# A change to a kernel

A Trainium2 kernel in raw Bass. Each change is traced through the code before it is run; then its result is given, and at the end why.

## The inputs

From the reference program:

~~~python
D_MODEL = 2048
BATCH = 1
SEQ = 256
DEPTH = 1
DEC_BATCH = 1
DEC_SEQ = 64
PAST_LEN = 512
CHUNK = 64
Q_BLOCK = 128
EPS = 1e-6
NEG_INF = -1e30
D_FF = 5632
DA_HEADS = 8
DA_HALF = 64
DA_HEAD_DIM = 2 * DA_HALF
DA_WIDTH = DA_HEADS * DA_HEAD_DIM
MLA_HEADS = 8
Q_LORA = 512
KV_LORA = 256
QK_NOPE = 128
QK_ROPE = 64
QK_HEAD = QK_NOPE + QK_ROPE
V_HEAD = 128
MLA_WIDTH = MLA_HEADS * V_HEAD
MIX_WIDTH = DA_WIDTH + MLA_WIDTH
IN_COLS = 3 * DA_WIDTH + Q_LORA + KV_LORA + QK_ROPE
ROPE_THETA = 10000.0
kernel_name = "hymba_diffattn_mla_macaron_stream"
_drawn_inputs = setup_inputs
def setup_inputs(seed: int = 0) -> dict:
    key = jax.random.key(seed)
    ks = jax.random.split(key, 32)
    f32 = jnp.float32
    L = DEPTH
    def nrm(k, shape, scale=1.0):
        return jax.random.normal(k, shape, f32) * scale
    def gain(k, n):
        return 1.0 + 0.05 * nrm(k, (L, n))
    return {
        "x_prompt": nrm(ks[0], (BATCH, SEQ, D_MODEL)),
        "x_sample": nrm(ks[1], (DEC_BATCH, DEC_SEQ, D_MODEL)),
        "cache_da_k": nrm(ks[2], (L, DEC_BATCH, PAST_LEN, DA_HEADS, DA_HEAD_DIM)),
        "cache_da_v": nrm(ks[3], (L, DEC_BATCH, PAST_LEN, DA_HEADS, DA_HEAD_DIM)),
        "cache_mla_ckv": nrm(ks[4], (L, DEC_BATCH, PAST_LEN, KV_LORA)),
        "cache_mla_krope": nrm(ks[5], (L, DEC_BATCH, PAST_LEN, QK_ROPE)),
        "ffn1_norm": gain(ks[6], D_MODEL),
        "ffn1_w_gate": nrm(ks[7], (L, D_MODEL, D_FF), D_MODEL ** -0.5),
        "ffn1_w_up": nrm(ks[8], (L, D_MODEL, D_FF), D_MODEL ** -0.5),
        "ffn1_w_down": nrm(ks[9], (L, D_FF, D_MODEL), D_FF ** -0.5),
        "mix_norm": gain(ks[10], D_MODEL),
        "w_in": nrm(ks[11], (L, D_MODEL, IN_COLS), D_MODEL ** -0.5),
        "da_lambda_q1": nrm(ks[12], (L, DA_HALF), 0.1),
        "da_lambda_k1": nrm(ks[13], (L, DA_HALF), 0.1),
        "da_lambda_q2": nrm(ks[14], (L, DA_HALF), 0.1),
        "da_lambda_k2": nrm(ks[15], (L, DA_HALF), 0.1),
        "da_subln": gain(ks[16], DA_HEAD_DIM),
        "mla_q_norm": gain(ks[17], Q_LORA),
        "mla_w_uq": nrm(ks[18], (L, Q_LORA, MLA_HEADS * QK_HEAD), Q_LORA ** -0.5),
        "mla_kv_norm": gain(ks[19], KV_LORA),
        "mla_w_ukv": nrm(ks[20], (L, KV_LORA, MLA_HEADS * (QK_NOPE + V_HEAD)), KV_LORA ** -0.5),
        "w_out": nrm(ks[21], (L, MIX_WIDTH, D_MODEL), MIX_WIDTH ** -0.5),
        "ffn2_norm": gain(ks[22], D_MODEL),
        "ffn2_w_gate": nrm(ks[23], (L, D_MODEL, D_FF), D_MODEL ** -0.5),
        "ffn2_w_up": nrm(ks[24], (L, D_MODEL, D_FF), D_MODEL ** -0.5),
        "ffn2_w_down": nrm(ks[25], (L, D_FF, D_MODEL), D_FF ** -0.5),
        "final_norm": 1.0 + 0.05 * nrm(ks[26], (D_MODEL,)),
    }
def setup_inputs(seed=0):
    import zlib
    import numpy as np
    out = dict(_drawn_inputs(seed))
    spreads = {}
    factors = {'cache_mla_krope': 2.711, 'da_lambda_q2': 8.0, 'mla_q_norm': 8.0, 'ffn2_norm': 3.25}
    for name, (base, spread) in spreads.items():
        noise = np.random.default_rng([zlib.crc32(name.encode()), seed]).standard_normal(out[name].shape)
        drawn = base * np.exp(spread * noise) if base else spread * noise
        out[name] = jnp.asarray(drawn.astype(out[name].dtype))
    for name, factor in factors.items():
        out[name] = (out[name] * factor).astype(out[name].dtype)
    return out
~~~

## The kernel

This version passes the check below. Parts that the changes do not touch are left out, as marked.

~~~python
from contextlib import ExitStack
import numpy as np
import concourse.bass as bass
from concourse import mybir
F32 = mybir.dt.float32
F32R = mybir.dt.float32r
ALU = mybir.AluOpType
ACT = mybir.ActivationFunctionType
AX_X = mybir.AxisListType.X
P = 128
D = 2048
KT = D // P
# ... lines 13 to 30 left out
EPS = 1e-6
# ... lines 32 to 51 left out
U_OA2 = U_UQ + 3
U_UKV = (U_OA2 + 2, U_OA2 + 4)
U_OA3 = (U_OA2 + 3, U_OA2 + 5)
U_OB = U_OA2 + 6
U_F2 = U_OB + 8
U_END = U_F2 + FFN_UNITS
GR_Z = FFN_GROUPS
GR_OA = GR_Z + 8
GR_UQ = GR_OA + 2
GR_ROPE = GR_UQ + 3
GR_OA2 = GR_ROPE + 1
GR_OA3 = GR_OA2 + 1
GR_OB = GR_OA3 + 1
GR_F2 = GR_OB + 8
H_STEPS = PARTS - 1 + 4
Z_COLS = [0, 1024, 2048, 512, 1536, 2560, 3072, 3584]
Z_WIDTH = [UC] * 7 + [KVL + ROPE]
Z_TILE = [3, 0, 1, 2]
W_ALL = 15488
X_TOK, S_ROWS, S_LROWS = 0, 11904, 12032
F_GS, F_H, F_SQ, F_ACC, F_V, F_T = 6144, 7424, 8704, 9984, 11264, 11584
D_QT, D_KT, D_VTOK, D_CKT, D_CV, D_P, D_AT, D_P3, D_CST, D_O0 = (
    0, 1280, 2560, 4096, 6144, 8192, 11008, 12032, 12160, 14208)
D_VT, D_KTOK, D_O1, D_QD = D_CST, D_P, D_P, D_CST + 1280
M_QN, M_QR, M_KN, M_WUV, M_VM, M_KR, M_P, M_AT = 0, 2560, 3840, 5120, 7168, 10752, 11584, 12992
M_CQ, M_CKV, M_KRAW, M_SQ, M_V, M_Y, M_T, M_CTOK = 0, 3840, 4480, 4800, 6080, 6400, 6720, 11584
M_QABS, M_QRD = 14400, 14976
M_SQ2, M_CCT, M_CCKV, M_CKR, M_RT = 7168, 8704, 9728, 12608, 13120
M_WUKT, M_OLAT = M_P, M_AT + 768
M_CNEW, M_CTNEW = 8192, 8320
JOB_HB = 9
J_UKT, J_K, J_QABS, J_V = (0, 1), (2, 3, 5, 6), 4, (7, 8)
PW, DPW = 1344, 1408
PH = SEQ + P
# ... lines 86 to 92 stand in the diff
          ffn2_norm, ffn2_gate, ffn2_up, ffn2_down, final_norm, table,
          y_prompt, y_sample, k_prompt, v_prompt, ckv_prompt, kr_prompt,
          k_sample, v_sample, ckv_sample, kr_sample):
    ctx = ExitStack()
    with ctx:
        def sb(name, shape, dt):
            return ctx.enter_context(nc.sbuf_tensor(name, shape, dt))
        def sem(name):
            return ctx.enter_context(nc.semaphore(name))
        xT = sb("xT", [P, KT, T], F32)
        mov_hi = sb("mov_hi", [P, KT, T], F32R)
        mov_lo = sb("mov_lo", [P, KT, T], F32R)
        raw = sb("raw", [P, RAW_SLOTS, UK * UC], F32)
        w_hi = sb("w_hi", [P, SPLIT_SLOTS, UK * UC], F32R)
        w_lo = sb("w_lo", [P, SPLIT_SLOTS, UK * UC], F32R)
        h_hi = sb("h_hi", [P, 2 * NTOK], F32R)
        h_lo = sb("h_lo", [P, 2 * NTOK], F32R)
        work = sb("work", [P, W_ALL], F32)
        tab = sb("tab", [P, C_ALL], F32)
        ones = sb("ones", [P, P], F32)
        gains = sb("gains", [P, G_ALL], F32)
# ... lines 114 to 120 stand in the diff
        ident = tab[:, C_ID:C_ID + P]
        id_in = sem("id_in")
        tab_in = sem("tab_in")
        gains_first = sem("gains_first")
        gains_in = sem("gains_in")
        gains_turned = sem("gains_turned")
        gains_set = sem("gains_set")
        lam_in = sem("lam_in")
        x_first = [sem(f"x_first{t}") for t in range(3)]
        x_in = [sem(f"x_in{q}") for q in range(4)]
        first_in = [sem(f"first_in{k}") for k in range(UK - 1)]
        raw_in = [sem(f"raw_in{i}") for i in range(RAW_SLOTS)]
        ck_in = sem("ck_in")
        cv_in = sem("cv_in")
        cc_in = sem("cc_in")
        wuv_in = sem("wuv_in")
        first_hi = sem("first_hi")
        first_lo = sem("first_lo")
        hi_done = sem("hi_done")
        lo_done = sem("lo_done")
        unit_used = sem("unit_used")
        drained = sem("drained")
        x_padded = sem("x_padded")
        x_turned = sem("x_turned")
        x_copied = sem("x_copied")
        x_hi = sem("x_hi")
        x_lo = sem("x_lo")
        x_sums = sem("x_sums")
        x_mean = sem("x_mean")
        x_root = sem("x_root")
        x_spread = sem("x_spread")
        x_rstd = sem("x_rstd")
        mov_hi_done = sem("mov_hi_done")
        mov_lo_done = sem("mov_lo_done")
# ... lines 155 to 171 left out
        scores_ready = sem("scores_ready")
        biased = sem("biased")
        max_ready = sem("max_ready")
        exp_done = sem("exp_done")
        rows_ready = sem("rows_ready")
        prompt_ready = sem("prompt_ready")
        at_ready = sem("at_ready")
        at_copied = sem("at_copied")
        fill_ready = sem("fill_ready")
        fill_drained = sem("fill_drained")
        pad_zero = sem("pad_zero")
        olat_ready = sem("olat_ready")
        olat_copied = sem("olat_copied")
        o_ready = sem("o_ready")
        o_split = sem("o_split")
        o_copied = sem("o_copied")
        o_hi_done = sem("o_hi_done")
        o_lo_done = sem("o_lo_done")
        lam_sq = sem("lam_sq")
        lam_sum = sem("lam_sum")
        lam_exp = sem("lam_exp")
        lam_ready = sem("lam_ready")
        n_sq = sem("n_sq")
        n_folded = sem("n_folded")
        n_sum = sem("n_sum")
        n_mean = sem("n_mean")
        n_root = sem("n_root")
        n_out = sem("n_out")
        n_hi = sem("n_hi")
        n_lo = sem("n_lo")
        swap_ready = sem("swap_ready")
        roped = sem("roped")
        c_ready = sem("c_ready")
        k_stored = sem("k_stored")
        v_stored = sem("v_stored")
        ctok_stored = sem("ctok_stored")
        y_stored = sem("y_stored")
        down_tile = sem("down_tile")
        y_tile = sem("y_tile")
        sq_tile = sem("sq_tile")
        acc_ready = sem("acc_ready")
        y_last = sem("y_last")
        y_gained = sem("y_gained")
        sq_folded = sem("sq_folded")
        tok_set = sem("tok_set")
        tok_sum = sem("tok_sum")
        tok_mean = sem("tok_mean")
        tok_root = sem("tok_root")
        tok_rstd = sem("tok_rstd")
        y_turned = sem("y_turned")
        y_even = sem("y_even")
        y_odd = sem("y_odd")
        ones_set = sem("ones_set")
        dve_chain = sem("dve_chain")
        act_chain = sem("act_chain")
        def wk(at, n, rows=slice(0, P)):
            return work[rows, at:at + n]
        def wk3(at, a, b, rows=slice(0, P)):
            return work[rows, at:at + a * b].rearrange("p (a b) -> p a b", a=a)
        def p_at(h):
            return D_P3 if h % HB == HB - 1 else D_P + DPW * (h % 2)
        def x_part(q, t):
            r0, rows = TOK[t]
            cols = slice(UC * q, UC * q + UC)
            return x_prompt[0, r0:r0 + rows, cols] if t < 2 else x_sample[0, :, cols]
        def x_tokens(q, t):
            return wk(X_TOK + t * D + UC * q, UC, slice(0, TOK[t][1]))
        def x_bank(j):
            return 4 + j % 4
        def y_rows(n):
            j, t, r0, rows = Y_JOBS[n]
            return (y_prompt[0, r0:r0 + rows, UC * j:UC * j + UC] if t < 2
                    else y_sample[0, :, UC * j:UC * j + UC])
        def y_tokens(n):
            j, t, r0, rows = Y_JOBS[n]
            return wk(Y_TOK + t * D + UC * j, UC, slice(0, rows))
# ... lines 248 to 295 left out
        def _(sp):
            def load(n, i, src, width=UC):
                if n >= RAW_SLOTS:
                    sp.wait_ge(lo_done, n - RAW_SLOTS + 1 + 12 * i)
                if n - RAW_SLOTS in U_UKV:
                    sp.wait_ge(job_ready, JOB_KV + JOB_HB * U_UKV.index(n - RAW_SLOTS) + J_UKT[1] + 1)
                dst = raw[:, n % RAW_SLOTS, :].rearrange("p (k c) -> p k c", k=UK)[:, :, 0:width]
                sp.dma_start(dst, src).then_inc(raw_in[n % RAW_SLOTS], 16)
            sp.dma_start(tab[:, 0:C_STACK], table[:, 0:C_STACK]).then_inc(id_in, 16)
            def x_load(q):
                for t in range(3):
                    sp.dma_start(x_tokens(q, t), x_part(q, t)).then_inc(x_in[q] if q else x_first[t], 16)
            def ffn_loads(u0, gate, up, down):
                if u0 == 0:
                    x_load(0)
                    for k in range(UK):
                        sp.dma_start(raw[:, 0, UC * k:UC * k + UC], gate[0, P * k:P * k + P, 0:UC]
# ... lines 313 to 321 left out
                if u0 == 0:
                    sp.dma_start(tab[:, C_STACK:C_ALL], table[:, C_STACK:C_ALL]).then_inc(tab_in, 16)
                with sp.Fori(0, PARTS - 1) as i:
# ... lines 325 to 333 left out
            def z_loads(z):
                for q in range(4):
                    n = U_Z + 4 * z + q
                    if z in (3, 6):
                        sp.wait_ge(lo_done, n - RAW_SLOTS + 1)
                        c = Z_COLS[z] + P * Z_TILE[q]
                        sp.dma_start(raw[:, n % RAW_SLOTS, :].rearrange("p (k c) -> p k c", k=KT),
# ... lines 341 to 347 left out
                load(n, 0, block_of(w_out, UC * rows, UC * cols))
            def ukv_load(hb):
                n = U_UKV[hb]
                sp.wait_ge(lo_done, n - RAW_SLOTS + 1)
                sp.dma_start(raw[:, n % RAW_SLOTS, :].rearrange("p (k c) -> p k c", k=2),
                             w_ukv[0, :, 1024 * hb:1024 * hb + 1024].rearrange("(k p) c -> p k c", p=P)
                             ).then_inc(raw_in[n % RAW_SLOTS], 16)
            for c in range(2):
                for q in range(2):
                    out_load(U_OA + 2 * c + q, q, c)
            uq = w_uq[0].rearrange("(k p) (h c) -> p k h c", p=P, c=QKH)
            for j in range(3):
                n = U_UQ + j
                sp.wait_ge(lo_done, n - RAW_SLOTS + 1)
                for k in range(UK):
                    dst = raw[:, n % RAW_SLOTS, UC * k:UC * k + UC]
                    if j == 0:
                        dst = dst.rearrange("p (h c) -> p h c", c=ROPE)
                        src = uq[:, k, :, DH:QKH]
                    else:
                        dst = dst.rearrange("p (h c) -> p h c", c=DH)
                        src = uq[:, k, HB * (j - 1):HB * j, 0:DH]
                    sp.dma_start(dst, src).then_inc(raw_in[n % RAW_SLOTS], 16)
            for q in range(2):
                out_load(U_OA2 + q, q, 2)
            sp.wait_ge(n_out, 4)
            for k in range(2):
                sp.dma_start(wk3(M_WUV + HEADS * DH * k, HEADS, DH),
                             w_ukv[0, P * k:P * k + P, :].rearrange("p (h v c) -> p h v c", v=2, c=DH)[:, :, 1, :]
                             ).then_inc(wuv_in, 16)
            for hb in range(2):
                ukv_load(hb)
                out_load(U_OA3[hb], hb, 3)
            for q in range(2):
# ... lines 382 to 389 stand in the diff
            sp.wait_ge(v_stored, 16 * 6)
            sp.wait_ge(ctok_stored, 16 * 6)
        @block.gpsimd
        def _(pool):
            pool.memset(ones[:, :], 1.0).then_inc(ones_set, 1)
            pool.wait_ge(raw_in[0], 16)
            for c, v in enumerate((lq1, lq2, lk1, lk2)):
                pool.dma_start(wk(S_LROWS, HALF, slice(c, c + 1)), v).then_inc(lam_in, 16)
            for col, g, n in ((G_MIX, mix_norm[0], KT), (G_F2, ffn2_norm[0], KT), (G_FIN, final_norm, KT),
                              (G_SUB, da_subln[0], 1), (G_Q, q_norm[0], 4), (G_KV, kv_norm[0], 2)):
                pool.dma_start(wk(S_ROWS, P, slice(col, col + n)),
                               g.rearrange("(j p) -> j p", p=P)).then_inc(gains_in, 16)
            def add_squares(e):
                for q in range(1, 4):
                    pool.wait_ge(squared, 4 * (e - 1) + q + 1)
                    if 3 * (e - 1) + q - 1 > 0:
                        pool.wait_ge(sq_added, 3 * (e - 1) + q - 1)
                    pool.tensor_tensor(wk(F_ACC, 4 * T), wk(F_ACC, 4 * T), wk(F_SQ, 4 * T),
                                       ALU.add).then_inc(sq_added, 1)
            def scale_gate(f, i):
                pool.wait_ge(silu_done, PARTS * f + 1 + i)
                pool.tensor_tensor(wk3(F_GS, 4, T), wk3(F_GS, 4, T), R4, ALU.mult).then_inc(gate_scaled, 1)
            def store_tokens(at, width, col, dst_prompt, dst_sample, stored):
                for t, (r0, rows) in enumerate(TOK):
                    dst = (dst_prompt[r0:r0 + rows, col:col + width] if t < 2
                           else dst_sample[:, col:col + width])
                    pool.dma_start(dst, wk(at[t], width, slice(0, rows))).then_inc(stored, 16)
            kp = k_prompt[0, 0].rearrange("s h d -> s (h d)")
            ks = k_sample[0, 0].rearrange("s h d -> s (h d)")
            vp = v_prompt[0, 0].rearrange("s h d -> s (h d)")
            vs = v_sample[0, 0].rearrange("s h d -> s (h d)")
            ck = cache_k[0, 0].rearrange("s h d -> s (h d)").rearrange("(k p) c -> p k c", p=P)
            cv = cache_v[0, 0].rearrange("s h d -> s (h d)").rearrange("(k p) c -> p k c", p=P)
            def mix_traffic():
                for hf in range(2):
                    cols = slice(UC * hf, UC * hf + UC)
                    if hf == 0:
                        pool.wait_ge(mov_lo_done, 4)
                    else:
                        pool.wait_ge(n_out, 1)
                    pool.dma_start(wk3(D_CST, 4, UC), ck[:, :, cols]).then_inc(ck_in, 16)
                    pool.dma_start(wk3(D_CV, 4, UC), cv[:, :, cols]).then_inc(cv_in, 16)
                    pool.wait_ge(job_drained, 10 * hf + 3)
                    store_tokens([D_KTOK + UC * t for t in range(3)], UC, UC * hf, kp, ks, k_stored)
                    pool.wait_ge(job_drained, 10 * hf + 7)
                    pool.memset(wk(D_QD, UC), 0.0).then_inc(qd_zero, 1)
                    pool.wait_ge(job_drained, 10 * hf + 10)
                    store_tokens([D_VTOK + UC * t for t in range(3)], UC, UC * hf, vp, vs, v_stored)
                pool.wait_ge(o_copied, 8)
                pool.dma_start(wk3(M_CCKV, 4, KVL),
                             cache_ckv[0, 0].rearrange("(k p) c -> p k c", p=P)).then_inc(cc_in, 16)
                kr_src = cache_kr[0, 0].rearrange("(k p) c -> p k c", p=P)
                for half in range(2):
                    pool.dma_start(wk3(M_CKR, 4, P)[:, :, ROPE * half:ROPE * half + ROPE],
                                 kr_src).then_inc(cc_in, 16)
            for f in range(2):
                scale_gate(f, 0)
                with pool.Fori(0, PARTS - 1) as i:
                    scale_gate(f, i + 1)
                if f == 0:
# ... lines 450 to 455 stand in the diff
                act.wait_ge(raw_in[n % RAW_SLOTS], raw_value(n, i))
                if n >= SPLIT_SLOTS:
                    act.wait_ge(unit_used, n - SPLIT_SLOTS + 1 + 12 * i)
                if cols is None:
                    act.copy(w_hi[:, n % SPLIT_SLOTS, :], raw[:, n % RAW_SLOTS, :]).then_inc(hi_done, 1)
                else:
                    for c, (to, at, w) in enumerate(cols):
                        last = act.copy(unit_cols(w_hi, n % SPLIT_SLOTS, to, w),
                                        unit_cols(raw, n % RAW_SLOTS, at, w))
                    last.then_inc(hi_done, 1)
            def next_hi(s, i=0):
                if s + 1 < U_END:
                    hi(s + 1, i, KV_COLS if U_Z + 28 <= s + 1 < U_Z + 32 else None)
            def moving_hi(e, q, col):
                for j in range(4 * q, 4 * q + 4):
                    last = act.activation(mov_hi[:, j, :], xT[:, j, :], ACT.Copy, scale=gains[:, col + j:col + j + 1])
                last.then_inc(mov_hi_done, 1)
            def square(e, q):
                if q >= 2 and e < 3:
                    act.wait_ge(sq_added, 3 * (e - 1) + q - 1)
                if q == 2 and e == 3:
                    act.wait_ge(sq_folded, 1)
                act.activation(wk(F_ACC if q == 0 else F_SQ, 4 * T),
                               xT[:, 4 * q:4 * q + 4, :].rearrange("p a b -> p (a b)"),
                               ACT.Square).then_inc(squared, 1)
            def root(e):
                act.wait_ge(mean_ready, e)
                act.activation(wk(F_T, T), wk(F_V, T), ACT.Sqrt).then_inc(root_ready, 1)
            def ffn(f, u0, g0):
                def silu(i):
                    act.wait_ge(drained, (g0 + 3 + 6 * (i - 1)) if not isinstance(i, int) else (g0 + 1))
                    act.activation(wk(F_GS, 4 * T), wk(F_GS, 4 * T), ACT.Silu).then_inc(silu_done, 1)
                def split_h(g, i):
                    act.wait_ge(drained, g + 1 + 6 * i)
# ... lines 490 to 551 left out
                def gain(j):
                    return act.activation(xT[:, j, :], xT[:, j, :], ACT.Copy, scale=gains[:, G_FIN + j:G_FIN + j + 1])
# ... lines 554 to 571 left out
                for q in range(4):
                    next_hi(u0 + FFN_UNITS - 4 + q)
                    if f == 1 and q == 0:
                        act.wait_ge(tok_set, 1)
                        act.activation(tok[:, 11:12], tok[:, 10:11], ACT.Sqrt)
# ... lines 577 to 593 left out
            def x_tile_hi(j):
                act.wait_ge(x_turned, j + 1)
                act.activation(mov_hi[:, j, :], ps[:, x_bank(j), 0:T], ACT.Copy,
                               scale=gains[:, G_F1 + j:G_F1 + j + 1]).then_inc(x_hi, 1)
# ... lines 598 to 604 left out
            def sum_x(t):
# ... lines 606 to 612 left out
                act.activation(wk(F_SQ, D, slice(0, rows)), wk(X_TOK + t * D, D, slice(0, rows)), ACT.Square,
                               accum_out=xs[0:rows, t:t + 1]).then_inc(x_sums, 1)
            def x_roots():
                act.wait_ge(x_mean, 1)
                act.activation(xs[:, 3:6], xs[:, 0:3], ACT.Sqrt).then_inc(x_root, 1)
            act.wait_ge(tok_set, 1)
            act.activation(tok[:, 11:12], tok[:, 10:11], ACT.Copy, scale=tok[:, 9:10])
# ... lines 620 to 649 left out
            def exps(c, src, p, scale):
                act.wait_ge(max_ready, c + 1)
                st = stat[:, c % 2, :]
                for k, (a, w) in enumerate(SEGS):
                    last = act.activation(wk(p + a, w), src(a, w), ACT.Exp, bias=st[:, 5 + k:6 + k],
                                          scale=scale, accum_out=st[:, 10 + k:11 + k])
                last.then_inc(exp_done, 1)
            def norm_root(k, v, y, n):
                act.wait_ge(n_mean, k)
                act.activation(wk(y, n), wk(v, n), ACT.Sqrt).then_inc(n_root, 1)
# ... lines 660 to 768 left out
            for hb in range(2):
                jk, c0 = JOB_KV + JOB_HB * hb, HEADS + 2 * hb
                def drain_k(hh):
                    n = jk + J_K[hh]
                    drain_job(n, wk(M_KN + SEQ * hh, SEQ), ps[:, job_bank(n), 0:SEQ])
                def drain_v(t):
                    n = jk + J_V[t]
                    drain_job(n, wk(M_VM + UC * t, UC), ps[:, job_bank(n), :])
                for a in range(2):
                    drain_job(jk + J_UKT[a], wk(M_WUKT + UC * a, UC), ps[:, job_bank(jk + J_UKT[a]), :])
                if hb == 0:
                    act.activation(tok[:, 11:12], tok[:, 10:11], ACT.Exp)
                else:
                    mla_o_hi(c0 - 1)
                drain_k(0)
                drain_k(1)
                drain_job(jk + J_QABS, wk(M_QABS, UC), ps[:, job_bank(jk + J_QABS), :])
                next_hi(U_UKV[hb])
                drain_k(2)
                drain_k(3)
                mla_exps(c0)
                drain_v(0)
                drain_v(1)
                mla_copy(c0)
                mla_exps(c0 + 1)
                next_hi(U_UKV[hb] + 1)
                olat_copy(c0)
                mla_o_hi(c0)
                mla_copy(c0 + 1)
                olat_copy(c0 + 1)
            next_hi(U_OB)
            mla_o_hi(HEADS + 3)
            next_hi(U_OB + 1)
            next_hi(U_OB + 2)
            next_hi(U_OB + 3)
            for q in range(4):
                next_hi(U_OB + 4 + q)
# ... lines 806 to 822 stand in the diff
            def link(ins):
                chain[0] += 1
                ins.then_inc(dve_chain, 1)
                dve.wait_ge(dve_chain, chain[0])
            def lo(n, i=0, cols=None):
                dve.wait_ge(hi_done, n + 1 + 12 * i)
                if cols is None:
                    dve.tensor_tensor(w_lo[:, n % SPLIT_SLOTS, :], raw[:, n % RAW_SLOTS, :],
                                      w_hi[:, n % SPLIT_SLOTS, :].bitcast(F32), ALU.subtract).then_inc(lo_done, 1)
                else:
                    for to, at, w in cols:
                        last = dve.tensor_tensor(unit_cols(w_lo, n % SPLIT_SLOTS, to, w),
                                                 unit_cols(raw, n % RAW_SLOTS, at, w),
                                                 unit_cols(w_hi, n % SPLIT_SLOTS, to, w).bitcast(F32), ALU.subtract)
                    last.then_inc(lo_done, 1)
            def next_lo(s, i=0):
                if s + 1 < U_END:
                    lo(s + 1, i, KV_COLS if U_Z + 28 <= s + 1 < U_Z + 32 else None)
            def moving_lo(e, q, col):
                dve.wait_ge(mov_hi_done, 4 * (e - 1) + q + 1)
                for j in range(4 * q, 4 * q + 4):
                    last = dve.scalar_tensor_tensor(mov_lo[:, j, :], xT[:, j, :], gains[:, col + j:col + j + 1],
                                                    mov_hi[:, j, :].bitcast(F32), ALU.mult, ALU.subtract)
                last.then_inc(mov_lo_done, 1)
            def newton(v, y, a, n):
                v, y, a = wk(v, n), wk(y, n), wk(a, n)
                link(dve.tensor_tensor(a, y, y, ALU.mult))
                link(dve.scalar_tensor_tensor(a, a, -0.5, v, ALU.mult, ALU.mult))
                return y, a
            def norm_mean(e, bank):
                dve.wait_ge(sq_added, 3 * (e - 1) + 3)
                link(dve.tensor_tensor(wk(F_ACC, 2 * T), wk(F_ACC, 2 * T), wk(F_ACC + 2 * T, 2 * T), ALU.add))
                dve.tensor_tensor(wk(F_ACC, T), wk(F_ACC, T), wk(F_ACC + T, T), ALU.add).then_inc(norm_folded, 1)
                dve.wait_ge(sum_ready, e)
                dve.tensor_scalar(wk(F_V, T), ps[:, bank, 0:T], 1.0 / D, EPS, ALU.mult, ALU.add).then_inc(mean_ready, 1)
            def norm_rest(e):
                dve.wait_ge(root_ready, e)
                link(dve.reciprocal(wk(F_T, T), wk(F_T, T)))
                y, a = newton(F_V, F_T, F_SQ, T)
                dve.scalar_tensor_tensor(rstd[:, :], a, 1.5, y, ALU.add, ALU.mult).then_inc(rstd_ready, 1)
                dve.wait_ge(rstd_ready, e)
            def ffn(f, u0, g0):
# ... lines 865 to 880 left out
                def drain_down(s, i, g, q):
                    dve.wait_ge(unit_used, s + 1 + 12 * i)
                    dve.scalar_tensor_tensor(xT[:, 4 * q:4 * q + 4, :], bank4(g), 0.5, xT[:, 4 * q:4 * q + 4, :],
                                             ALU.mult, ALU.add).then_inc(drained, 1)
# ... lines 885 to 964 left out
                    tail_steps(u0 + FFN_UNITS - 1, g0 + FFN_GROUPS - 1)
            def fold(to, src, n):
                return dve.tensor_tensor(wk(to, n), wk(to, n), wk(src, n), ALU.add)
            def first_folds():
                dve.wait_ge(squared, 10)
                fold(F_ACC, F_SQ, 4 * T).then_inc(sq_folded, 1)
                dve.wait_ge(sq_folded, 1)
                link(fold(F_ACC, F_ACC + 2 * T, 2 * T))
                link(fold(F_ACC, F_ACC + T, T))
            def tail_steps(s, g):
                def drain_last(m):
                    if m < 3:
                        dve.wait_ge(down_tile, m + 1)
                    else:
                        dve.wait_ge(unit_used, s + 1)
                    dve.scalar_tensor_tensor(xT[:, 12 + m, :], bank4(g)[:, m, :], 0.5, xT[:, 12 + m, :],
                                             ALU.mult, ALU.add).then_inc(y_tile, 1)
                drain_last(0)
                drain_last(1)
                dve.wait_ge(squared, 11)
                link(fold(F_SQ, F_SQ + 2 * T, 2 * T))
                link(fold(F_SQ, F_SQ + T, T))
                drain_last(2)
                link(fold(F_ACC, F_SQ, T))
                dve.wait_ge(sq_tile, 1)
                link(fold(F_ACC, last_sq(0), T))
                dve.wait_ge(sq_tile, 2)
                fold(F_ACC, last_sq(1), T).then_inc(acc_ready, 1)
                drain_last(3)
                for m in range(4):
                    dve.wait_ge(sq_tile, m + 1)
                    last = dve.tensor_scalar(xT[:, 12 + m, :], xT[:, 12 + m, :], gains[:, G_FIN + 12 + m:G_FIN + 13 + m],
                                             None, ALU.mult)
# ... lines 998 to 1004 stand in the diff
                                         mov_hi[:, j, :].bitcast(F32), ALU.mult, ALU.subtract).then_inc(x_lo, 1)
            def copy_x(j):
                dve.tensor_copy(xT[:, j, :], ps[:, x_bank(j), 0:T]).then_inc(x_copied, 1)
            def first_part_lo(n, k):
                dve.wait_ge(first_hi if k < UK - 1 else hi_done, 3 * n + k + 1 if k < UK - 1 else n + 1)
                cols = slice(UC * k, UC * k + UC)
                dve.tensor_tensor(w_lo[:, n % SPLIT_SLOTS, cols], raw[:, n, cols],
                                  w_hi[:, n % SPLIT_SLOTS, cols].bitcast(F32), ALU.subtract).then_inc(first_lo if k < UK - 1 else lo_done, 1)
            def x_norm():
                dve.wait_ge(x_sums, 3)
                dve.tensor_scalar(xs[:, 0:3], xs[:, 0:3], 1.0 / D, EPS, ALU.mult, ALU.add).then_inc(x_mean, 1)
                dve.wait_ge(x_root, 1)
                y, a, v = xs[:, 3:6], xs[:, 6:9], xs[:, 0:3]
                link(dve.reciprocal(y, y))
                link(dve.tensor_tensor(a, y, y, ALU.mult))
                link(dve.tensor_tensor(a, a, v, ALU.mult))
                link(dve.tensor_scalar(a, a, -0.5, 1.5, ALU.mult, ALU.add))
                link(dve.tensor_tensor(a, a, y, ALU.mult))
                dve.wait_ge(ones_set, 1)
                for t, (r0, rows) in enumerate(TOK):
                    last = dve.tensor_scalar(wk(F_ACC + P * t, P, slice(0, rows)), ones[0:rows, :],
                                             xs[0:rows, 6 + t:7 + t], None, ALU.mult)
                last.then_inc(x_rstd, 1)
            def x_spread_out():
                dve.wait_ge(x_spread, 1)
                dve.tensor_copy(rstd[:, :], ps[:, 4, 0:T]).then_inc(x_rstd, 1)
                dve.wait_ge(gains_turned, 3)
                dve.tensor_copy(gains[:, KT:G_ALL], ps[:, 5, KT:G_ALL]).then_inc(gains_set, 1)
                dve.tensor_copy(lamin[:, 0:4], ps[0:HALF, 6, 0:4]).then_inc(gains_set, 1)
                dve.wait_ge(gains_set, 3)
                dve.wait_ge(x_rstd, 2)
            dve.wait_ge(gains_turned, 1)
            dve.tensor_copy(gains[:, 0:KT], ps[:, 0, 0:KT]).then_inc(gains_set, 1)
# ... lines 1038 to 1072 left out
            def inverse_sums(c):
                dve.wait_ge(exp_done, c + 1)
                st = stat[:, c % 2, :]
                link(dve.reciprocal(st[:, 15:20], st[:, 10:15]))
                return st
            def maxes(c, prompt, sample, scale):
# ... lines 1079 to 1081 left out
                link(dve.tensor_reduce(st[:, 4:5], sample, AX_X, ALU.max))
                dve.tensor_scalar(st[:, 5:10], st[:, 0:5], -scale, None, ALU.mult).then_inc(max_ready, 1)
            def bias_and_max(h):
# ... lines 1085 to 1093 left out
                dve.scalar_tensor_tensor(wk3(p, 2, PH), over(tab[:, C_DIST:C_DIST + PH], 2), -SLOPES[h],
                                         ps[:, b:b + 2, 0:PH], ALU.mult, ALU.add)
                dve.scalar_tensor_tensor(wk(p + 768, PAST), tab[:, C_DISTS:C_DISTS + PAST], -SLOPES[h],
                                         ps[:, b + 2, :], ALU.mult, ALU.add)
                dve.scalar_tensor_tensor(wk(p + 768 + PAST, DEC), tab[:, C_DISTS + PAST:C_DISTS + KEYS], -SLOPES[h],
                                         ps[:, b, PH:PH + DEC], ALU.mult, ALU.add).then_inc(biased, 1)
# ... lines 1100 to 1105 left out
            def da_norm(hf, j):
                if j == 1:
                    dve.wait_ge(n_sum, hf + 1)
                    dve.tensor_scalar(wk3(D_CKT, 4, T), ps[:, 4 * hf:4 * hf + 4, 0:T], 1.0 / DH, EPS, ALU.mult,
                                      ALU.add).then_inc(n_mean, 1)
                if j in (2, 3):
                    dve.wait_ge(n_root, hf + 1)
                    y = wk(D_CV + 2 * T * (j - 2), 2 * T)
                    link(dve.reciprocal(y, y))
                if j == 4:
                    newton(D_CKT, D_CV, D_KT, 4 * T)
                if j == 5:
                    y, a = wk(D_CV, 4 * T), wk(D_KT, 4 * T)
                    link(dve.scalar_tensor_tensor(y, a, 1.5, y, ALU.add, ALU.mult))
                    dve.scalar_tensor_tensor(wk(D_O1 if hf else D_O0, 4 * T), wk(D_QT, 4 * T),
                                             gains[:, G_SUB:G_SUB + 1], y, ALU.mult, ALU.mult).then_inc(n_out, 1)
            for hf in range(2):
                z_steps(3 * hf)
                if hf == 0:
# ... lines 1125 to 1128 left out
                    link(dve.memset(lam[:, 5:10], 1.0))
                z_steps(3 * hf + 1, D_QT)
                z_drain(3 * hf + 1, D_KT)
                if hf == 0:
                    dve.wait_ge(lam_exp, 1)
                    link(dve.scalar_tensor_tensor(lam[:, 6:7], lam[:, 1:2], LAM_INIT, lam[:, 0:1],
                                                  ALU.subtract, ALU.subtract))
                    dve.tensor_copy(lam[:, 8:9], lam[:, 6:7])
                    link(dve.tensor_copy(lam[64:128, 9:10], lam[64:128, 6:7]))
                z_steps(3 * hf + 2)
                z_drain(3 * hf + 2, D_VT)
                def da_combine(h):
                    st = inverse_sums(h)
                    link(dve.tensor_tensor(st[:, 15:20], st[:, 15:20], lam[:, 5:10], ALU.mult))
# ... lines 1143 to 1146 left out
                    link(ins)
                    for at, w, k in rows:
                        ins = dve.scalar_tensor_tensor(wk(p + at, w), wk(p + PH + at, w), st[:, k + 1:k + 2],
                                                       wk(p + at, w), ALU.mult, ALU.add)
# ... lines 1151 to 1153 left out
                def copy_o(h):
# ... lines 1155 to 1159 left out
                    dve.tensor_tensor(wk(at + SEQ, DEC), wk(at + SEQ, DEC), o[:, SEQ + DEC:SEQ + 2 * DEC],
                                      ALU.add).then_inc(o_copied, 1)
# ... lines 1162 to 1180 left out
            def latent_fold(k, at, tiles):
                dve.wait_ge(n_sq, k)
                if tiles == 4:
                    link(dve.tensor_tensor(wk(at, 2 * T), wk(at, 2 * T), wk(at + 2 * T, 2 * T), ALU.add))
                dve.tensor_tensor(wk(at, T), wk(at, T), wk(at + T, T), ALU.add).then_inc(n_folded, 1)
            def latent_mean(k, bank, tiles):
                dve.wait_ge(n_sum, k)
                dve.tensor_scalar(wk(M_V, T), ps[:, bank, 0:T], 1.0 / (P * tiles), EPS, ALU.mult,
                                  ALU.add).then_inc(n_mean, 1)
            def latent_root(k):
                dve.wait_ge(n_root, k)
                link(dve.reciprocal(wk(M_Y, T), wk(M_Y, T)))
                y, a = newton(M_V, M_Y, M_T, T)
                link(dve.scalar_tensor_tensor(y, a, 1.5, y, ALU.add, ALU.mult))
# ... lines 1195 to 1206 left out
            def drain_out(s, g, c):
                dve.wait_ge(unit_used, s + 1)
                dve.tensor_tensor(xT[:, 4 * c:4 * c + 4, :], bank4(g), xT[:, 4 * c:4 * c + 4, :],
                                  ALU.add).then_inc(drained, 1)
# ... lines 1211 to 1220 left out
            link(dve.tensor_tensor(wk(M_RT + T, T), ps[:, 6, 0:T], sin, ALU.mult))
            dve.tensor_tensor(wk(M_KR, T), wk(M_RT, T), wk(M_RT + T, T), ALU.add).then_inc(roped, 1)
# ... lines 1223 to 1240 left out
            link(dve.memset(wk(M_QRD, 4 * P), 0.0))
            dve.wait_ge(swap_ready, 2)
            dve.tensor_tensor(wk3(M_RT, 4, T), bank4(GR_ROPE), over(sin, 4), ALU.mult).then_inc(drained, 1)
            link(dve.tensor_tensor(wk3(M_QR, 4, T), wk3(M_QR, 4, T), over(cos, 4), ALU.mult))
            dve.wait_ge(drained, GR_ROPE + 1)
            link(dve.tensor_tensor(wk(M_QR, 4 * T), wk(M_QR, 4 * T), wk(M_RT, 4 * T), ALU.add))
# ... lines 1247 to 1257 left out
            def mask_and_max(c):
                dve.wait_ge(scores_ready, c + 1)
                b = pair_half((c - HEADS) // 2)
                for end in (SEQ, PH):
                    hidden = ps[0:64, b:b + 2, end - 64:end]
                    ins = dve.tensor_scalar(hidden, hidden, NEG, None, ALU.add)
                link(ins)
# ... lines 1265 to 1267 left out
                dve.wait_ge(at_ready, c)
                for k, (a, w) in enumerate(SEGS):
                    ins = dve.tensor_scalar(wk(M_P + a, w), wk(M_P + a, w), st[:, 15 + k:16 + k], None, ALU.mult)
                ins.then_inc(rows_ready, 1)
            def drain_fill(k):
                dve.wait_ge(fill_ready, k + 1)
                x = xT[:, 12 + k % 4, :]
                dve.tensor_tensor(x, ps[:, fill_bank(k), 0:T], x, ALU.add).then_inc(
                    fill_drained if k < 7 else drained, 1)
            def mla_o_lo(c):
                dve.wait_ge(o_hi_done, c - HEADS + 3)
                j, b = 2 * c - HEADS, turned_half(c)
                dve.tensor_tensor(mov_lo[:, j:j + 2, :], ps[:, b:b + 2, 0:T], mov_hi[:, j:j + 2, :].bitcast(F32),
                                  ALU.subtract).then_inc(o_lo_done, 1)
            for hb in range(2):
                c0 = HEADS + 2 * hb
                if hb == 1:
                    mla_o_lo(c0 - 1)
                next_lo(U_UKV[hb])
                mask_and_max(c0)
                mla_scale(c0)
                drain_fill(4 * hb)
                mask_and_max(c0 + 1)
                drain_fill(4 * hb + 1)
                mla_scale(c0 + 1)
                next_lo(U_UKV[hb] + 1)
                drain_fill(4 * hb + 2)
                mla_o_lo(c0)
                drain_fill(4 * hb + 3)
            for j in range(8):
                next_lo(U_OB + j)
                if j == 0:
                    mla_o_lo(HEADS + 3)
                if j >= 6:
                    moving_lo(2, j - 6, G_F2)
                drain_out(U_OB + j, GR_OB + j, j % 4)
            ffn(1, U_F2, GR_F2)
            dve.wait_ge(tok_sum, 1)
            dve.tensor_scalar(tok[:, 0:3], ps[:, 3, 0:3 * P:P], 1.0 / D, EPS, ALU.mult, ALU.add).then_inc(tok_mean, 1)
            dve.wait_ge(tok_mean, 1)
            dve.wait_ge(tok_root, 1)
            y, a, v = tok[:, 3:6], tok[:, 6:9], tok[:, 0:3]
            link(dve.reciprocal(y, y))
            link(dve.tensor_tensor(a, y, y, ALU.mult))
            link(dve.scalar_tensor_tensor(a, a, -0.5, v, ALU.mult, ALU.mult))
            dve.scalar_tensor_tensor(a, a, 1.5, y, ALU.add, ALU.mult).then_inc(tok_rstd, 1)
            dve.wait_ge(tok_rstd, 1)
            for n, (j, t, r0, rows) in enumerate(Y_JOBS):
                if n % 2 == 1:
                    dve.wait_ge(y_turned, n + 1)
                    dve.tensor_scalar(y_tokens(n), ps[0:rows, y_bank(n), :],
                                      tok[0:rows, 6 + t:7 + t], None, ALU.mult).then_inc(y_odd, 1)
        @block.tensor
        def _(pe):
            def triple(out, w, x, first, last):
                pe.matmul(out, w[0], x[0], start=first, stop=False)
                pe.matmul(out, w[0], x[1], start=False, stop=False)
                return pe.matmul(out, w[1], x[0], start=False, stop=last)
            def unit(n, i, g, gi, moving, first, last, tiles=4, tile_ready=None, frees=False, between=None,
                     tile_done=None):
                if n > 3:
                    pe.wait_ge(lo_done, n + 1 + 12 * i)
                if first and g >= 2:
                    pe.wait_ge(drained, half_free(g) + gi)
                out = bank4(g)
                order = ([(m, k) for m in range(tiles) for k in range(UK)] if tile_ready is None else
                         [(m, k) for k in range(UK) for m in range(tiles)])
                for at, (m, k) in enumerate(order):
                    if tile_ready is not None and m == 0:
                        tile_ready(k)
                    if between is not None and at in between:
                        between[at]()
                    c = UC * k + P * m
                    w = (w_hi[:, n % SPLIT_SLOTS, c:c + P], w_lo[:, n % SPLIT_SLOTS, c:c + P])
                    ins = triple(out[:, m, :], w, moving(k), first and k == 0, last and k == UK - 1)
                    if frees and m == 0 and k == 0:
                        ins.then_inc(unit_used, 1)
                    if tile_done is not None and m < tiles - 1 and k == UK - 1:
                        ins.then_inc(tile_done, 1)
                ins.then_inc(unit_used, 1)
            def mov(q):
# ... lines 1349 to 1410 left out
            def turn_tile(j, t):
                r0 = TOK[t][0]
                return pe.transpose(ps[:, x_bank(j), r0:r0 + P], wk(X_TOK + t * D + P * j, P), ident)
# ... lines 1414 to 1781 left out
            def y_job(n):
                j, t, r0, rows = Y_JOBS[n]
                if n >= 7:
                    pe.wait_ge(y_odd if n % 2 == 0 else y_even, (n - 7) // 2 + 1)
# ... lines 1786 to 1799 left out
            token_sums(last_sq(3), False, True).then_inc(tok_sum, 1)
# ... lines 1801 to 1828 left out
_OUTS = [(1, SEQ, D), (1, DEC, D),
# ... lines 1830 to 1842 left out
~~~

## The check

Each version is built for the chip and then run in the instruction-level simulator with its race detector on. The run must end, and the outputs must be finite and agree with the reference within bounds. A version can fail by a data race, a semaphore race, a deadlock, NaN or inf, wrong values, a read of memory that it has not written, or a refusal by the build. The simulator fills memory that was never written with NaN and refuses most reads of bytes that still belong to an earlier tile.

## Change 1, to the kernel above

~~~diff
--- before.py
+++ after.py
@@ -86,7 +86,6 @@
 SEGS = [(0, SEQ), (PH, SEQ), (SEQ, P), (PH + SEQ, P), (2 * PH, KEYS)]
 KV_COLS = [(0, 0, KVL + ROPE), (KVL + ROPE, KVL, ROPE)]
 Y_TOK = 0
-Y_FIRST = 8
 def build(nc, x_prompt, x_sample, cache_k, cache_v, cache_ckv, cache_kr,
           ffn1_norm, ffn1_gate, ffn1_up, ffn1_down, mix_norm, w_in,
           lq1, lk1, lq2, lk2, da_subln, q_norm, w_uq, kv_norm, w_ukv, w_out,
@@ -114,7 +113,7 @@
         rstd = sb("rstd", [P, T], F32)
         lamin = sb("lamin", [HALF, 6], F32)
         lam = sb("lam", [P, 10], F32)
-        tok = sb("tok", [P, 12], F32)
+        tok = sb("tok", [P, 13], F32)
         xs = sb("xs", [P, 12], F32)
         stat = sb("stat", [P, 2, 20], F32)
         ps = ctx.enter_context(nc.psum_tensor("ps", [P, 8, 512], F32))
@@ -382,8 +381,8 @@
                 for c in range(4):
                     out_load(U_OB + 4 * q + c, 2 + q, c)
             ffn_loads(U_F2, ffn2_gate, ffn2_up, ffn2_down)
-            for n in range(Y_FIRST):
-                sp.wait_ge(y_odd if n % 2 else y_even, n // 2 + 1)
+            for n in range(0, 12, 2):
+                sp.wait_ge(y_even, n // 2 + 1)
                 sp.dma_start(y_rows(n), y_tokens(n)).then_inc(y_stored, 16)
             sp.wait_ge(y_stored, 16 * 12)
             sp.wait_ge(k_stored, 16 * 6)
@@ -450,6 +449,9 @@
                     add_squares(1)
                     mix_traffic()
                     add_squares(2)
+            for n in range(1, 12, 2):
+                pool.wait_ge(y_odd, n // 2 + 1)
+                pool.dma_start(y_rows(n), y_tokens(n)).then_inc(y_stored, 16)
         @block.scalar
         def _(act):
             def hi(n, i=0, cols=None):
@@ -806,17 +808,14 @@
                 if q > 0:
                     out_steps(q - 1)
             ffn(1, U_F2, GR_F2)
-            act.wait_ge(tok_mean, 1)
-            act.activation(tok[:, 3:6], tok[:, 0:3], ACT.Sqrt).then_inc(tok_root, 1)
+            act.wait_ge(tok_sum, 1)
+            act.activation(tok[:, 3:6], ps[:, 3, 0:3 * P:P], ACT.Sqrt, scale=1.0 / D, bias=tok[:, 12:13]).then_inc(tok_root, 1)
             act.wait_ge(tok_rstd, 1)
             for n, (j, t, r0, rows) in enumerate(Y_JOBS):
                 if n % 2 == 0:
                     act.wait_ge(y_turned, n + 1)
                     act.activation(y_tokens(n), ps[0:rows, y_bank(n), :], ACT.Copy,
                                    scale=tok[0:rows, 6 + t:7 + t]).then_inc(y_even, 1)
-            for n in range(Y_FIRST, 12):
-                act.wait_ge(y_odd if n % 2 else y_even, n // 2 + 1)
-                act.dma_start(y_rows(n), y_tokens(n)).then_inc(y_stored, 16)
         @block.vector
         def _(dve):
             chain = [0]
@@ -998,7 +997,8 @@
                 last.then_inc(y_last, 1)
             dve.memset(wk(X_TOK + 2 * D, D, slice(DEC, P)), 0.0).then_inc(x_padded, 1)
             dve.memset(xs[:, :], 1.0)
-            dve.memset(tok[:, :], 1.0).then_inc(tok_set, 1)
+            dve.memset(tok[:, 12:13], EPS)
+            dve.memset(tok[:, 0:12], 1.0).then_inc(tok_set, 1)
             def x_tile_lo(j):
                 dve.wait_ge(x_hi, j + 1)
                 dve.scalar_tensor_tensor(mov_lo[:, j, :], ps[:, x_bank(j), 0:T], gains[:, G_F1 + j:G_F1 + j + 1],
~~~

### Trace

1. Hunks in order.
- Constants: `Y_FIRST = 8` is removed.
- `tok` grows from 12 to 13 fp32 columns.
- SP tail: stores jobs 0, 2, 4, 6, 8, 10 only, waiting on `y_even` and incrementing `y_stored`.
- Pool tail: stores jobs 1, 3, 5, 7, 9, 11, waiting on `y_odd` and incrementing `y_stored`.
- ACT tail: `tok_mean` wait replaced by `tok_sum`. The Sqrt now reads `ps[:, 3, 0:3 * P:P]` with a scale and bias `tok[:, 12:13]`. Its own DMA loop for jobs 8 to 11 goes.
- DVE start: one memset becomes two, EPS in column 12 and 1.0 in columns 0 to 11. The second increments `tok_set`.

2. `Y_FIRST`: its two printed uses were the SP range and the ACT range, and both are rewritten. The left-out lines around `y_job` cannot be checked for another use, and no printed line shows one.

3. Space for `tok`: the growth is 4 bytes per partition, too small to need a sum. Existing slices of `tok` end at 12, so the new column overlaps none of them.

4. SP stores, by trips. n=0 waits `y_even >= 1`, n=4 waits 3, n=10 waits 6. ACT increments `y_even` once per even job after writing `y_tokens(n)`: six increments, in job order. The last wait is met by job 10. Each DMA reads exactly the tile whose increment it awaited.

5. Pool stores, by trips. n=1 waits `y_odd >= 1`, n=5 waits 3, n=11 waits 6. DVE increments `y_odd` after each odd job, six times. Could Pool be blocked before this loop? Its earlier work includes the `for f in range(2)` body with `scale_gate(f, ...)`, `add_squares` and `mix_traffic`, FFN and mixing work that finishes before the final token work. Nothing printed in that body awaits a y store, so no cycle forms.

6. Does `y_stored` still reach its target? SP contributes 6 × 16 = 96 and Pool 6 × 16 = 96, in all 192. The only printed wait is SP's `sp.wait_ge(y_stored, 16 * 12)` = 192. That is the full sum, so partial completions of one DMA cannot stand in for another. Two queues feeding one counter is harmless at the full total. Source and destination have one dtype and are plain copies, which the Pool queue may issue.

7. Do the Pool stores overlap bytes still being written? `y_tokens(n)` occupies `Y_TOK + t * D + UC * j` inside 0 to 6144, a separate block for each job. `F_GS` begins at 6144. After a store begins, the printed tail writes no finished block again, so this closes.

8. Did the removed ACT loop carry waits that something else needed? It waited on `y_odd` and `y_even` only for its own DMAs. After it, ACT issues nothing. Final completion is held by SP on `y_stored`.

9. New bias operand: who writes `tok[:, 12:13]`? DVE does, `dve.memset(tok[:, 12:13], EPS)`, right before the memset that increments `tok_set`. ACT executes `act.wait_ge(tok_set, 1)` at its start, long before the Sqrt. The first memset has no increment of its own. Is it complete when the second increments? VectorE's queue is strict FIFO and the two memsets are adjacent there, with the increment on completion of the later one. The preceding `xs` memset relies on the same order. Many waited DVE results also lie between this memset and the tail, so the value is in place.

10. Legality and value of the Sqrt. Input is PSUM fp32 with step 128, columns 0, 128, 256 of a 512-column bank: shape [P, 3]. Output is `tok[:, 3:6]`, shape [P, 3] in SBUF. Bias is [P, 1]. The old value was sqrt(sum/D + EPS) via `tok[:, 0:3]`; the new one is sqrt(sum × 1/D + EPS). The affine is one fused step, so only rounding differs, and the Newton correction uses `tok[:, 0:3]` from DVE. Numerically equivalent.

11. Ordering of `tok` columns. DVE reads `tok[:, 3:6]` only after `dve.wait_ge(tok_root, 1)`. DVE writes `tok[:, 0:3]`, which ACT no longer reads. DVE also waits for `tok_mean` itself before using v, so removing ACT's wait strands nothing in SBUF.

12. Who accesses PSUM bank 3 now? PE: `token_sums(last_sq(3), False, True).then_inc(tok_sum, 1)`. DVE: `dve.wait_ge(tok_sum, 1)`, then `dve.tensor_scalar(tok[:, 0:3], ps[:, 3, 0:3*P:P], ...)` incrementing `tok_mean`. ACT: `act.wait_ge(tok_sum, 1)`, then `act.activation(tok[:, 3:6], ps[:, 3, 0:3*P:P], ...)`. Both wait for PE, so the data is written. Is ACT ordered against DVE? ACT waits on `tok_sum` alone before the read; DVE waits on `tok_root` only after its own read. Neither order is forced. The same value of one semaphore releases both, so on an ordinary schedule the two reads begin together in the same bank and all four quadrants.

13. Are two reads harmless? The Trainium skill's page "PSUM — Partial Sum Buffer" says no two engines may access one bank and quadrant at once, reads against reads included: ScalarE read with VectorE read raised `PSUM_COLLISION` and mostly returned wrong data. In the old code ACT read SBUF after `tok_mean`, so DVE had bank 3 alone. The new read removes exactly that separation.

14. A second question on bank 3: can a `y_job` transpose overwrite it before ACT has read it? `if n >= 7` waits for job n-7, which indicates seven rotating banks, with bank 3 perhaps apart. `y_bank` and lines 1801 to 1828 are left out, so this stays open and carries no weight in the verdict.

15. Deadlock at the tail: `tok_sum` releases DVE and ACT; ACT gives `tok_root`; DVE gives `tok_rstd`; ACT and DVE then drain y jobs. PE's waits at n >= 7 ask for increments of earlier jobs only. For n=7 it is `y_even >= 1`; for n=11 it is `y_even >= 3`, given by job 4. No cycle exists.

16. Weighing: stores, counts, bias column and arithmetic close. The one fault found is the unordered ACT and DVE access to PSUM bank 3 after `tok_sum`, a bank conflict likely on every schedule, since both engines are released together. The remaining doubt is whether the checker counts two reads of the same bank as a conflict; if it does not, nothing else printed fails. The forecast is a data race of the PSUM bank kind.

Verdict before the run: it fails with a data race (chance of passing: 42 in 100).

### Result

The version failed with a data race.

~~~text
PsumBankConflict: PSUM bank conflict (core 0): Activation READ(ps) and the earlier DVE READ(ps) both use PSUM bank 3, partitions 0-31, and nothing orders them: the earlier instruction is DVE instruction #936 and engine Activation is only synchronized with DVE instructions through #931.
Prior Instruction I-2476 : DVE TensorScalarPtr wait:S[tok_sum]>=1 out=[dt.float32@tok_set:[[13, 128], [1, 3]]] in=[dt.float32@ps_set+1536:[[4096, 128], [128, 3]], 0.00048828125, 0.000001] op0=AluOpType.mult reverse0=False op1=AluOpType.add reverse1=False apply_transpose=False is_tensor_scalar_addr=False is_scalar_tensor_tensor=False is_tensor_tensor_scan=False negate_second_output=False  update:S[tok_mean]++1
Current Instruction I-1407 : ACT Activation wait:S[tok_sum]>=1 out=[dt.float32@tok_set+3:[[13, 128], [1, 3]]] in=[dt.float32@ps_set+1536:[[4096, 128], [128, 3]], dt.float32@tok_set+12:[[13, 128], [1, 1]], 0.00048828125, 0] func=ActivationFunctionType.Sqrt  update:S[tok_root]++1
~~~

## Trying a fix

Step 12 found this: prior I-2476 is the DVE mean and current I-1407 the ACT Sqrt, both released by `tok_sum`, on bank 3, with ACT synchronized only through DVE #931, before #936. Waiting for `tok_root` before the mean orders them and keeps Sqrt's direct PSUM read.

~~~diff
--- before.py
+++ after.py
@@ -1304,7 +1304,7 @@
             ffn(1, U_F2, GR_F2)
             dve.wait_ge(tok_sum, 1)
+            dve.wait_ge(tok_root, 1)
             dve.tensor_scalar(tok[:, 0:3], ps[:, 3, 0:3 * P:P], 1.0 / D, EPS, ALU.mult, ALU.add).then_inc(tok_mean, 1)
             dve.wait_ge(tok_mean, 1)
-            dve.wait_ge(tok_root, 1)
             y, a, v = tok[:, 3:6], tok[:, 6:9], tok[:, 0:3]
             link(dve.reciprocal(y, y))
~~~

ACT's Sqrt completes before DVE reads bank 3, and `tok_mean` now follows both reads, so any left-out PE wait on it covers both. ACT no longer waits for `tok_mean`, so no cycle forms, and no count changes. The remaining doubts are PE's reuse of bank 3 if it rests on no such wait, and Pool and SP sharing `y_stored`, which is awaited only at 192. A pass is likely. Chance of passing: 88 in 100.

The patched version stopped with an error in the simulator.

~~~text
RuntimeError: Attempt to update semaphore #196 y_stored in software dma but it must start at 0 and instead its value is 16
~~~

### A second try, on top of the first

The bank conflict is no longer reported, and a second fault of the change, which the first one hid, now shows. The message says a software DMA found `y_stored`, semaphore 196, at 16 where it must start at 0. The change moved the odd stores to Pool, whose DMAs are software-generated, while SP's even stores increment the same semaphore. Job 0's store waits only for `y_even >= 1` and adds 16; Pool's first store waits for `y_odd >= 1`, so SP's 16 can already stand there. Step 6 checked only the total. Pool needs a semaphore that no other queue increments. SP then awaits 6 × 16 = 96 on each. Pool's other printed store semaphores, `k_stored` and `v_stored`, have no SP increment in the printed lines.

~~~diff
--- before.py
+++ after.py
@@ -206,4 +206,5 @@
         ctok_stored = sem("ctok_stored")
         y_stored = sem("y_stored")
+        y_odd_stored = sem("y_odd_stored")
         down_tile = sem("down_tile")
         y_tile = sem("y_tile")
@@ -385,5 +386,6 @@
                 sp.wait_ge(y_even, n // 2 + 1)
                 sp.dma_start(y_rows(n), y_tokens(n)).then_inc(y_stored, 16)
-            sp.wait_ge(y_stored, 16 * 12)
+            sp.wait_ge(y_stored, 16 * 6)
+            sp.wait_ge(y_odd_stored, 16 * 6)
             sp.wait_ge(k_stored, 16 * 6)
             sp.wait_ge(v_stored, 16 * 6)
@@ -452,5 +454,5 @@
             for n in range(1, 12, 2):
                 pool.wait_ge(y_odd, n // 2 + 1)
-                pool.dma_start(y_rows(n), y_tokens(n)).then_inc(y_stored, 16)
+                pool.dma_start(y_rows(n), y_tokens(n)).then_inc(y_odd_stored, 16)
         @block.scalar
         def _(act):
~~~

Pool's first odd store finds `y_odd_stored` at 0, and only Pool adds to it. Six SP stores and six Pool stores reach 96 each, exactly what SP awaits, so the end still covers all twelve. One more semaphore is needed, which the 256 on the core, of which some are reserved, likely allow. The run already reached the final stores, so what remains is a late fault in the last jobs or their values; a pass is likely. Chance of passing: 92 in 100.

The patched version passed the check.

The run confirms both tries together: no conflict or semaphore error remains and the outputs agree, though not on a chip. The run of the first try had already shown that the bank message was gone. The patch cures both faults. It gives up only the overlap of the two reads of bank 3; ACT still takes its root from PSUM and Pool still stores the odd jobs. What the first forecast says of left-out PE waits on `tok_mean` remains a guess.

## Why change 1 failed

The rule for the first fault comes from its message and from the Trainium skill's page "PSUM — Partial Sum Buffer": two engines may not access one bank and quadrant at once, reads against reads included. Before the change, ACT waited for `tok_mean`, which the DVE read increments, and then took its input from SBUF.

The second fault has its own rule: a semaphore that a software DMA increments must stand at 0 when the first software DMA uses it. The second run's message says it, and the Trainium skill's page "DMA: Bandwidth & Descriptors" asks for a dedicated semaphore that is 0 at its first DMA use. Before the change, SP and ACT issued the y stores, so no software DMA of the printed lines touched `y_stored`.

The bank fault is real on the chip as well: for ScalarE and VectorE reads of one bank and quadrant that overlap in time, the PSUM page reports a hardware error and mostly wrong data, with fewer wrong elements for smaller reads.

The trace in hindsight. Step 12 decided the first failure, by listing the waits of both bank 3 readers, and step 13 supplied the rule. The first result settles the doubt in step 16: the checker does count two reads as a conflict. Step 6 recounts correctly, 96 + 96 = 192, but its claim that two queues feeding one counter is harmless at the full total is false once one of them is Pool's: the run of the first try stopped on `y_stored`. For the same reason step 16 is wrong that nothing else printed fails. The kernel before the change fed `y_stored` from SP and ACT and passed. The patched version passed with a separate semaphore for Pool's stores. Steps 2 and 14 met left-out lines, and the seven rotating banks in step 14 are a guess drawn from `if n >= 7`.

To carry over. When an engine's input moves from an SBUF copy to the PSUM original, look for a wait that orders its read against every other engine that reads or writes the same bank and quadrant; a shared wait on the producer does not order two readers. When a DMA moves to the Pool queue, check also that its semaphore is still 0 at that queue's first use, not only that the total is right.
